# A change to a kernel

A Trainium2 kernel in Tile. Each change is traced through the code before it is run; then its result is given, and at the end why.

## The inputs

From the reference program:

~~~python
D_MODEL = 1024
BATCH = 1
SEQ = 512
DEPTH = 2
GROUP_WIDTH = D_MODEL // 4
D_MIX = 4 * GROUP_WIDTH
EPS = 1e-6
GLA_HEADS = 4
GLA_DK = GROUP_WIDTH // (2 * GLA_HEADS)
GLA_DV = GROUP_WIDTH // GLA_HEADS
GLA_GATE_RANK = 16
GLA_GATE_NORM = 16.0
GLA_CHUNK = 64
DIFF_HEADS = 4
DIFF_DH = GROUP_WIDTH // (2 * DIFF_HEADS)
DIFF_DV = 2 * DIFF_DH
DIFF_BLOCK = 128
ROPE_THETA = 10000.0
S5_CH = 16
S5_GROUPS = GROUP_WIDTH // S5_CH
S5_STATE = 64
LRU_WIDTH = GROUP_WIDTH
LRU_BLOCKS = 4
LRU_BLOCK = LRU_WIDTH // LRU_BLOCKS
LRU_CONV = 4
LRU_C = 8.0
D_FF = 4 * D_MODEL
SPLITS = (GLA_HEADS * GLA_DK, GLA_HEADS * GLA_DK, GLA_HEADS * GLA_DV, GLA_GATE_RANK, GLA_HEADS * GLA_DV,
          DIFF_HEADS * 2 * DIFF_DH, DIFF_HEADS * 2 * DIFF_DH, DIFF_HEADS * DIFF_DV,
          GROUP_WIDTH,
          LRU_WIDTH, LRU_WIDTH)
D_IN = sum(SPLITS)
kernel_name = "hybrid_parallel_gla_diff_s5_rglru"
_first_inputs = setup_inputs
_narrow_inputs = setup_inputs
~~~

## The kernel

This version passes the check below. Parts that the changes do not touch are left out, as marked.

~~~python
import math
from contextlib import ExitStack
import numpy as np
import concourse.bass as bass
import concourse.tile as tile
from concourse import mybir
from concourse._compat import with_exitstack
F32 = mybir.dt.float32
F32R = mybir.dt.float32r
BF16 = mybir.dt.bfloat16
I32 = mybir.dt.int32
AF = mybir.ActivationFunctionType
# ... lines 13 to 15 left out
P = 128
T = 512
# ... lines 18 to 22 left out
        return E.tiny.tile([P, n], F32, tag=f"{tag}{s}", name=f"{tag}{s}")
# ... lines 24 to 45 left out
        return E.tiny.tile([P, n], F32, tag=f"{tag}{s}", name=f"{tag}{s}")
# ... lines 47 to 80 left out
C_ID, C_COS, C_SIN, C_CM, C_GM, C_GI, C_BO, C_N = 0, 128, 640, 1152, 1280, 1408, 1536, 1544
def host_consts():
# ... lines 83 to 85 left out
    ang = (np.arange(T, dtype=np.float32)[:, None] * inv[None, :]).astype(np.float32)
    p = np.arange(P)
    sgn = np.where((p % 32) < 16, -1.0, 1.0)
    c[:, C_COS:C_COS + T] = np.cos(ang.astype(np.float64)).astype(np.float32).T[p % 16]
    c[:, C_SIN:C_SIN + T] = np.sin(ang.astype(np.float64)).astype(np.float32).T[p % 16] * sgn[:, None]
# ... lines 91 to 101 left out
def hybrid_trunk(ctx, tc, I, out, consts):
    nc = tc.nc
    E = Env()
    E.nc, E.tc = nc, tc
    v, act, pool, pe, sync = nc.vector, nc.scalar, nc.gpsimd, nc.tensor, nc.sync
    cp = ctx.enter_context(tc.tile_pool(name="cp", bufs=1))
    wp = ctx.enter_context(tc.tile_pool(name="wp", bufs=1))
    sp = ctx.enter_context(tc.tile_pool(name="sp", bufs=1))
    E.tiny = ctx.enter_context(tc.tile_pool(name="tiny", bufs=1))
    psg = ctx.enter_context(tc.tile_pool(name="psg", bufs=1, space=PSUM))
    E.psm = ctx.enter_context(tc.tile_pool(name="psm", bufs=4, space=PSUM))
    uid = [0]
# ... lines 114 to 134 stand in the diff
        pool.memset(t[:, 0:P], 0.0)
    def add_rows(key, ap, rows, width, col=0, st=0):
        sync.dma_start(stage[st][fill[st]:fill[st] + rows, col:col + width], ap)
        PVI[key] = st * P + fill[st]
        fill[st] += rows
    for k in ("ln_mix_pre", "ln_mix_post", "ln_ffn_pre", "ln_ffn_post"):
# ... lines 141 to 145 left out
    for k in ("gla_norm", "diff_norm"):
        sync.dma_start(stage[0][fill[0]:fill[0] + 2, 0:64], I[k])
        add_rows(k, I[k], 2, 64, col=64)
    for k in ("s5_a_re", "s5_a_im"):
        add_rows(k, I[k].rearrange("l (j g) s -> (l j) (g s)", g=2), 16, P, st=1)
    for k in ("diff_lq1", "diff_lk1", "diff_lq2", "diff_lk2"):
        add_rows(k, I[k], 2, 32, st=1)
    lsx = cp.tile([P, 16], F32, name="lsx")
    pool.memset(lsx, 0.0)
    sync.dma_start(lsx[0:2, :], I["s5_log_step"].rearrange("l (j g) -> g (l j)", g=2))
    sync.dma_start(C[:, P:], consts[:, P:])
    ident = C[:, C_ID:C_ID + P]
    E.ident = ident
    specs = []
    def add_w(ap, kc, c0):
        specs.append(ap[kc * P:(kc + 4) * P, c0:c0 + 256].rearrange("(k p) c -> p k c", p=P))
# ... lines 162 to 164 left out
    def w_load(upto):
        while pos[0] <= min(upto, len(specs) - 1):
            i = pos[0]
            raws[i] = wp.tile([P, 4, 256], F32, tag="raw", name=f"raw{i}", bufs=NRAW)
            sync.dma_start(raws[i], specs[i])
            pos[0] += 1
    def w_split(upto):
        while pos[1] <= min(upto, len(specs) - 1):
            i = pos[1]
            w_load(i)
            h = wp.tile([P, 4, 256], F32R, tag="wh", name=f"wh{i}", bufs=NSPL)
            lo = wp.tile([P, 4, 256], F32R, tag="wl", name=f"wl{i}", bufs=NSPL)
            act.copy(h, raws[i])
            v.tensor_tensor(lo, raws[i], h.bitcast(F32), ALU.subtract)
            splits[i] = (h, lo)
            del raws[i]
            pos[1] += 1
    def w_get(i):
        w_split(i + 1)
        w_load(i + NRAW)
        return splits[i]
    def mm3(ps, wh, wl, xh, xl, first, last):
        pe.matmul(ps, wh, xh, start=first, stop=False)
        pe.matmul(ps, wh, xl, start=False, stop=False)
        pe.matmul(ps, wl, xh, start=False, stop=last)
    def gemm_T(wids, xs, consume, korder=False, m0=0):
        ps = {}
# ... lines 192 to 194 left out
        for kh in range(2):
            if korder and kh == 0:
                W = [w_get(w[kh]) for w in wids]
                for k in range(4):
                    for ct in range(len(wids)):
                        for mm in range(2):
                            cs = slice(mm * P, mm * P + P)
# ... lines 202 to 204 left out
            else:
                for ct in range(len(wids)):
                    W = w_get(wids[ct][kh])
                    for mm in range(2):
                        for k in range(4):
                            cs = slice(mm * P, mm * P + P)
# ... lines 211 to 216 left out
    def gemm_tok(wids, xs, consume):
        W = [w_get(wids[0]), w_get(wids[1])]
        for b2 in range(2):
            ps = pg()
            for bb in range(2):
                b = 2 * b2 + bb
                o = ps[:, bb * 256:bb * 256 + 256]
                ts_ = slice(b * P, b * P + P)
                for kk in range(8):
                    h, lo = W[kk // 4]
                    k = kk % 4
                    pe.matmul(o, xs[kk][0][:, ts_], h[:, k, :], start=kk == 0, stop=False)
                    pe.matmul(o, xs[kk][1][:, ts_], h[:, k, :], start=False, stop=False)
# ... lines 230 to 237 stand in the diff
        else:
            act.activation(h, src, AF.Copy, scale=scale)
            v.scalar_tensor_tensor(lo, src, scale, h.bitcast(F32), ALU.mult, ALU.subtract)
        return h, lo
# ... lines 242 to 254 left out
    class SumSq:
        def __init__(self):
            self.acc = None
        def add(self, src):
            sq = w2("sq")
            act.activation(sq, src, AF.Square)
            if self.acc is None:
                self.acc = sq
            else:
                v.tensor_tensor(self.acc, self.acc, sq, ALU.add)
        def tok(self):
            ps = psm()
            for b in range(4):
                pe.matmul(ps[:, b:b + 1], self.acc[:, b * P:b * P + P], C[:, C_BO + 6:C_BO + 7],
                          start=True, stop=True)
            return ps[:, 0:4]
    def bcast_tok(col4):
        ps = psm()
        for b in range(4):
            pe.matmul(ps[:, b * P:b * P + P], col4[:, b:b + 1].to_broadcast([P, P]), ident,
                      start=True, stop=True)
        return ps
    PV = cp.tile([P, 2 * P], F32, name="PV")
    for s in range(2):
        ps = psm()
        pe.transpose(ps[:, 0:P], stage[s][:, 0:P], ident)
        act.copy(PV[:, s * P:s * P + P], ps[:, 0:P])
    def pv(key, l, n, c=0, w=1):
        i = PVI[key] + l * n + c
        return PV[:, i:i + w]
    ps_ls = psm()
    pe.matmul(ps_ls[:, 0:16], C[:, C_GI:C_GI + P], lsx, start=True, stop=True)
    ls_sb = cp.tile([P, 16], F32, name="ls_sb")
    v.tensor_copy(ls_sb, ps_ls[:, 0:16])
    cmask = cp.tile([P, P], BF16, name="cmask")
    identb = cp.tile([P, P], BF16, name="identb")
    gmask = cp.tile([P, P], mybir.dt.uint8, name="gmask")
    rst = cp.tile([P, 512], F32, name="rst")
    def setup_small():
        pool.tensor_copy(cmask, C[:, C_CM:C_CM + P])
        pool.tensor_copy(identb, ident)
        pool.tensor_copy(gmask, C[:, C_GM:C_GM + P])
        pool.memset(rst, 1.0)
        pool.memset(rst.rearrange("p (c t) -> p c t", t=64)[:, :, 0:1], 0.0)
        lam = pv("lru_lambda", 0, 2, 0, 4)
        na, t, s, s2, p = (small(4, f"sf{i}", 1) for i in range(5))
        v.scalar_tensor_tensor(na, lam, -1.0, lam, ALU.mult, ALU.min)
        _, ex = tiny_exp(E, v, na, "el", 4)
# ... lines 303 to 311 left out
        spos = cp.tile([P, 4], F32, name="spos")
        sneg = cp.tile([P, 4], F32, name="sneg")
# ... lines 314 to 316 left out
        E.spos, E.sneg = spos, sneg
        pr = cp.tile([P, 4], F32, name="lampr")
        v.tensor_tensor(pr[:, 0:2], pv("diff_lq1", 0, 1, 0, 2), pv("diff_lk1", 0, 1, 0, 2), ALU.mult)
        v.tensor_tensor(pr[:, 2:4], pv("diff_lq2", 0, 1, 0, 2), pv("diff_lk2", 0, 1, 0, 2), ALU.mult)
        ps = psm()
        pe.matmul(ps[:, 0:4], C[:, C_BO + 6:C_BO + 7].to_broadcast([P, P]), pr, start=True, stop=True)
        sm = small(4, "lams", 1)
        v.tensor_copy(sm, ps[:, 0:4])
        _, ex = tiny_exp(E, v, sm, "el", 4)
        E.lamv = []
        E.dn = []
        for l in range(NL):
            lv = cp.tile([P, 2], F32, name=f"lamv{l}")
            v.memset(lv[:, 0:1], 1.0)
            v.scalar_tensor_tensor(lv[:, 1:2], ex[:, 2 + l:3 + l], LAM_INIT[l], ex[:, l:l + 1],
                                   ALU.subtract, ALU.subtract)
            E.lamv.append(lv)
            dn = cp.tile([P, 1], F32, name=f"dn{l}")
# ... lines 335 to 352 stand in the diff
        yield
        are, aim, ls = pv("s5_a_re", l, 8, 0, 8), pv("s5_a_im", l, 8, 0, 8), ls_sb[:, 8 * l:8 * l + 8]
        tt = v.tensor_tensor
        n = 8
        def t8(s, w=1):
            return E.tiny.tile([P, w * n], F32, tag=f"sp_{s}", name=nm(s))
        _, step = tiny_exp(E, v, ls, "ea", n)
# ... lines 360 to 363 left out
        em, mag = tiny_exp(E, v, z, "eb", 2 * n)
# ... lines 365 to 371 left out
        cmw, snw = tiny_cis(E, v, phi, "ci", 8 * n)
        csw = t8("cs", 8)
        v.tensor_scalar(csw, cmw, 1.0, None, ALU.add)
        cm, sn = cmw[:, 0:8], snw[:, 0:8]
        yield
        nr, ni, ar = t8("nr"), t8("ni"), t8("ar")
        v.scalar_tensor_tensor(nr, em, 1.0, cm, ALU.add, ALU.mult)
        tt(nr, nr, em, ALU.add)
        tt(ni, mag, sn, ALU.mult)
        v.tensor_scalar(ar, nr, 1.0, None, ALU.add)
        den, t1, cr, ci = t8("den"), t8("t1"), t8("cr"), t8("ci")
# ... lines 383 to 386 left out
        tt(cr, nr, are, ALU.mult)
        tt(t1, ni, aim, ALU.mult)
        tt(cr, cr, t1, ALU.add)
        tt(cr, cr, den, ALU.mult)
        tt(ci, ni, are, ALU.mult)
        tt(t1, nr, aim, ALU.mult)
        tt(ci, ci, t1, ALU.subtract)
        tt(ci, ci, den, ALU.mult)
        yield
        g = E.prep_eng
        def bc(x, m, j=slice(0, 8)):
# ... lines 398 to 457 stand in the diff
                ps = psm()
                for j in range(4):
                    pe.transpose(ps[:, j * 128:j * 128 + 128], bx[c][h][:, j * 128:j * 128 + 128], ident)
                act.copy(S["G"][c][h], ps)
                yield
        for h in range(2):
            pool.memset(S["M"][h], 0.0)
            ps = psm()
            for jj in range(4):
                j = 4 * h + jj
# ... lines 468 to 478 stand in the diff
                            pe.matmul(ps[32 * s:32 * s + 32, q0 + 32:q0 + 32 + m],
                                      bx[c][h][:, jj * 128 + 96:jj * 128 + 128],
                                      S["CA"][c][h][:, jj * 128:jj * 128 + m],
                                      start=c == 0, stop=c == 1, tile_position=(0, 32 * s))
            for s in range(4):
                ps_ = slice(32 * s, 32 * s + 32)
                act.copy(S["M"][h][ps_].rearrange("p (j c) -> p j c", j=4)[:, :, 32 * s:128],
                         ps[ps_].rearrange("p (j c) -> p j c", j=4)[:, :, 32 * s:128])
            yield
        for h in range(2):
            js = slice(4 * h, 4 * h + 4)
            ct, st, rc = (S[k][h].rearrange("p (j c) -> p j c", j=4) for k in ("COS", "SIN", "RC"))
            pool.memset(ct[:, :, 0:1], 1.0)
            pool.memset(st[:, :, 0:1], 0.0)
            for e in range(7):
                m = 1 << e
                wr, wi = (w[:, 8 * e + 8:8 * e + 16] for w in (csw, snw))
                cmul(ct[:, :, m:2 * m], st[:, :, m:2 * m], ct[:, :, 0:m], st[:, :, 0:m],
                     bc(wr, m, js), bc(wi, m, js), 4, m)
                yield
            pool.tensor_copy(rc, bc(m4, 128, js))
            pool.memset(rc[:, :, 0:1], 0.0)
            yield
    def s5_gen(l, u):
        S = E.S[l]
        dcol = pv("s5_d", l, 2, 0, 2)
        wgt = w2("wglu")
        wg = [wgt[:, 256 * k:256 * k + 256] for k in range(2)]
        for k in range(2):
            sync.dma_start(wg[k], I["s5_w_glu"][l, k * P:k * P + P, :])
        u4 = []
        for a in range(2):
            ps = psm()
            for jj in range(4):
                for s in range(4):
                    pe.matmul(ps[32 * s:32 * s + 32, jj * 128:jj * 128 + 128],
                              ident[:, 32 * jj:32 * jj + 32], u[a][:, s::4],
                              start=True, stop=True, tile_position=(0, 32 * s))
            t = w2("u4")
            act.copy(t, ps)
            u4.append(t)
        yield
        X = [[None, None], [None, None]]
        for a in range(2):
            pvv = [psm(), psm()]
            for c in range(2):
                for jj in range(4):
                    cs = slice(jj * 128, jj * 128 + 128)
                    pe.matmul(pvv[c][:, cs], S["G"][c][a][:, cs], u4[a][:, cs], start=True, stop=True)
            yield
            ct, st, rc = S["COS"][a], S["SIN"][a], S["RC"][a]
            t1, t2, t3, t4 = (w2("st") for _ in range(4))
            v.tensor_tensor(t1, pvv[0], ct, ALU.mult)
            v.tensor_tensor(t4, pvv[0], st, ALU.mult)
            v.tensor_tensor(t2, pvv[1], st, ALU.mult)
# ... lines 534 to 541 left out
            for c in range(2):
                q1, q2, xo = w2("q"), w2("q"), w2("X")
                xv = xo.rearrange("p (j c) -> p j c", j=4)
                pool.memset(xv[:, :, 0:1], 0.0)
                v.tensor_tensor(q1, zr, ct if c == 0 else st, ALU.mult)
                v.tensor_tensor(q2, zi, st if c == 0 else ct, ALU.mult)
                a1, a2 = (x.rearrange("p (j c) -> p j c", j=4)[:, :, 0:127] for x in (q1, q2))
                v.tensor_tensor(xv[:, :, 1:128], a1, a2, ALU.subtract if c == 0 else ALU.add)
                X[a][c] = xo
                yield
        yg = []
        for a in range(2):
            ps = psm()
            for s in range(4):
                for mm in range(3):
                    for jj in range(4):
                        if mm == 0:
                            lhs = S["M"][a][:, jj * 128 + 32 * s:jj * 128 + 32 * s + 32]
                            rhs = u4[a][:, jj * 128:jj * 128 + 128]
                        else:
                            lhs = S["CA"][mm - 1][a][:, jj * 128 + 32 * s:jj * 128 + 32 * s + 32]
                            rhs = X[a][mm - 1][:, jj * 128:jj * 128 + 128]
                        pe.matmul(ps[32 * jj:32 * jj + 32, s::4], lhs, rhs,
                                  start=mm == 0, stop=mm == 2, tile_position=(0, 32 * jj))
# ... lines 566 to 570 left out
            yg.append(t)
            yield
        for m in range(2):
            ps = psm()
            for k in range(2):
                pe.matmul(ps, wg[k][:, m * P:m * P + P], yg[k], start=k == 0, stop=k == 1)
            sg = w2("sg")
            act.activation(sg, ps, AF.Sigmoid, bias=pv("s5_b_glu", l, 2, m))
            o = w2("o")
            v.tensor_tensor(o, yg[m], sg, ALU.mult)
            E.mix[4 + m] = hl(o)
            yield
    def lru_gen(l, xr, gt):
# ... lines 584 to 592 left out
        for a in range(2):
            xc = w2("xc")
            cw = [pv("lru_conv_w", l, 8, 2 * t + a) for t in range(4)]
            v.tensor_scalar(xc, xr[a], cw[3], pv("lru_conv_b", l, 2, a), ALU.mult, ALU.add)
            for t in (2, 1, 0):
                s = 3 - t
                v.scalar_tensor_tensor(xc[:, s:512], xr[a][:, 0:512 - s], cw[t], xc[:, s:512], ALU.mult, ALU.add)
# ... lines 600 to 604 left out
            act.activation(r, pr, AF.Sigmoid, bias=pv("lru_b_a", l, 2, a))
            act.activation(i, pi, AF.Sigmoid, bias=pv("lru_b_x", l, 2, a))
            th = w2("th")
            act.activation(th, r, AF.Tanh, scale=E.spos[:, 2 * l + a:2 * l + a + 1])
            v.tensor_tensor(i, i, xc, ALU.mult)
            sets.append((r, i, th))
            yield
        As = []
        for a in range(2):
            r, i, th = sets[a]
            at = w2("a")
            act.activation(at, r, AF.Exp, scale=E.sneg[:, 2 * l + a:2 * l + a + 1])
            As.append(at)
# ... lines 618 to 625 left out
        for a in range(2):
# ... lines 627 to 629 left out
            h = w2("hh")
# ... lines 631 to 633 left out
        for a in range(2):
            gg = w2("gg")
            act.activation(gg, gt[a], AF.Gelu_apprx_tanh)
            o = w2("o")
# ... lines 638 to 648 stand in the diff
                pe.matmul(pst[:, 4 * b + 2 * a:4 * b + 2 * a + 2], sq[:, b * P:b * P + P],
                          C[:, C_BO:C_BO + 2], start=True, stop=True)
            og.append(t)
        yield
        ms = small(16, "ms")
        v.tensor_scalar(ms, pst[:, 0:16], 1.0 / 64, EPS, ALU.mult, ALU.add)
        rs = rsqrt(ms, 16)
        yield
        for a in range(2):
            ps = psm()
            for b in range(4):
                for hh in range(2):
                    c = 4 * b + 2 * a + hh
# ... lines 662 to 668 stand in the diff
            else:
                src = og[a]
            v.tensor_tensor(o, src, ps, ALU.mult)
# ... lines 672 to 698 stand in the diff
        v.tensor_tensor(kst.rearrange("p (c t) -> p c t", t=64), kd.rearrange("p (c t) -> p c t", t=64),
                        dec.to_broadcast([P, 8, 64]), ALU.mult)
# ... lines 701 to 707 stand in the diff
        for b in range(4):
# ... lines 709 to 715 stand in the diff
            kt.append(t)
        yield
        pkv = psm()
        for c in range(7):
            b, e = c // 2, c % 2
            for h in range(4):
# ... lines 722 to 728 stand in the diff
                                   eb[:, c * 64 + 63:c * 64 + 64], pkv[:, c * 64:c * 64 + 64],
                                   ALU.mult, ALU.add)
        yield
        ams = []
        for b in range(4):
            ps = psm()
# ... lines 735 to 741 stand in the diff
                              ps.rearrange("p (h i) -> p h i", h=4))
            ams.append(am)
            yield
        po = [psm(), psm()]
        for b in range(4):
            bs = slice(b * P, b * P + P)
            for hh in range(2):
                for a in range(2):
                    h = 2 * a + hh
                    pe.matmul(po[a][64 * hh:64 * hh + 64, bs], vt[b][:, 64 * h:64 * h + 64],
                              ams[b][:, h * P:h * P + P], start=True, stop=False, tile_position=(0, 64 * hh),
                              skip_group_check=True)
            for e in range(2):
# ... lines 755 to 757 left out
                cs = slice(c * 64, c * 64 + 64)
                for hh in range(2):
                    for a in range(2):
                        pe.matmul(po[a][64 * hh:64 * hh + 64, cs], St[:, c * 64 - 64:c * 64],
# ... lines 762 to 768 stand in the diff
        v.tensor_tensor(t, x, cosr, ALU.mult)
        v.tensor_tensor(sh, sh, sinr, ALU.mult)
# ... lines 771 to 795 stand in the diff
                    pp, mx = [], small(2, "mx")
                    sm = small(2, "sum")
                    nb = small(2, "nb")
                    for c in range(2):
                        ps = psm()
                        pe.matmul(ps[:, 0:n], qz[2 * hh + c][:, i * P:i * P + P], kr[:, 0:n],
                                  start=True, stop=False, skip_group_check=True)
                        pe.matmul(ps[:, i * P:n], identb, cmask, start=False, stop=True, skip_group_check=True)
                        v.reduce_max(mx[:, c:c + 1], ps[:, 0:n], axis=AX.X)
                        pp.append(ps)
                    v.tensor_scalar(nb, mx, -sc, None, ALU.mult)
                    pr = []
                    for c in range(2):
                        p = w2("p")
                        act.activation(p[:, 0:n], pp[c][:, 0:n], AF.Exp, bias=nb[:, c:c + 1], scale=sc,
                                       accum_out=sm[:, c:c + 1])
                        pr.append(p)
# ... lines 813 to 818 left out
                    v.scalar_tensor_tensor(w[:, 0:n], pr[0][:, 0:n], rr[:, 0:1], pr[1][:, 0:n], ALU.mult, ALU.add)
                    pt = psm()
                    for kb in range(i + 1):
# ... lines 822 to 843 stand in the diff
    def advance(n):
        for _ in range(n):
            if not bgs:
                return
            g = bgs.pop(0)
            try:
                next(g)
                bgs.append(g)
            except StopIteration:
                pass
    def run(gen, rate):
        acc = 0.0
        for _ in gen:
# ... lines 857 to 860 left out
    def drain():
        while bgs:
            advance(1)
    COL = dict(gqk=0, gv=256, gog=528, dq=784, dk=1040, dv=1296, u=1552, rx=1808, rg=2064)
    order_in = [ORDER0, ORDER1]
    WID = {}
    for l in range(NL):
        for name in order_in[l]:
            if name == "glr":
# ... lines 870 to 877 left out
        for qd in range(4):
            if qd == 0:
                for g2 in range(2):
# ... lines 881 to 884 left out
                    WID[l, "f1", qd, g2] = [(ids[ct, 0], ids[ct, 1]) for ct in range(2)]
            else:
                for ct in range(4):
                    WID[l, "f1", qd, ct] = [tuple(add_w(I["ffn_w1"][l], 4 * kh, 1024 * qd + 256 * ct)
                                                  for kh in range(2))]
            for ct in range(4):
                WID[l, "f2", qd, ct] = [tuple(add_w(I["ffn_w2"][l], 8 * qd + 4 * kh, 256 * ct)
                                              for kh in range(2))]
# ... lines 893 to 898 stand in the diff
            act.activation(junk, xin[b][h], AF.Square, accum_out=ssq8[:, 2 * b + h:2 * b + h + 1])
    for c in range(8):
# ... lines 901 to 909 stand in the diff
    v.tensor_scalar(ms, ms, 1.0 / D, EPS, ALU.mult, ALU.add)
    rtok = rsqrt(ms, 4)
    rtok_keep = cp.tile([P, 4], F32, name="rtok0")
# ... lines 913 to 915 left out
    def post_norm(l, gkey, fscale, chunks, ssq, g2key, l2, last):
# ... lines 917 to 930 left out
            sc = s2
        bcp = bcast_tok(sc)
        nss = SumSq()
# ... lines 934 to 945 stand in the diff
        ms = small(4, "ms4")
        v.tensor_scalar(ms, pst, 1.0 / D, EPS, ALU.mult, ALU.add)
        y = rsqrt(ms, 4)
        keep = small(4, "rkeep")
        v.tensor_copy(keep, y)
        return keep
    for l in range(NL):
# ... lines 953 to 984 stand in the diff
            return f
        def glr_gen():
# ... lines 987 to 993 stand in the diff
                act.copy(w[:, :, 0:16], rv[:, 4 * kh:4 * kh + 4])
                v.tensor_tensor(w[:, :, 16:32], rv[:, 4 * kh:4 * kh + 4], w[:, :, 0:16].bitcast(F32), ALU.subtract)
            ps = pg()
            for kk in range(8):
# ... lines 998 to 1004 stand in the diff
        started = set()
        def maybe_start():
            def have(*ks):
                return all(k in done for k in ks)
            if "s5" not in started and have("u"):
                started.add("s5")
                bgs.append(s5_gen(l, st["u"]))
            if "lru" not in started and have("rx", "rg"):
                started.add("lru")
# ... lines 1014 to 1020 stand in the diff
        if l == 0:
            for _ in s5_prep_gen(0):
                pass
        done = set()
        for i, name in enumerate(order_in[l]):
            if name == "glr":
                g = glr_gen()
# ... lines 1028 to 1034 stand in the diff
            maybe_start()
        drain()
        assert len(E.mix) == 8, E.mix.keys()
        ssq = SumSq()
        M = [None] * 8
        def ev_out(m, ps):
            t = w2("m")
            act.copy(t, ps)
            M[m] = t
            ssq.add(ps)
        mx = [E.mix[k] for k in range(8)]
# ... lines 1046 to 1051 stand in the diff
        if l + 1 < NL:
            bgs.append(s5_prep_gen(l + 1))
        for qd in range(4):
            SQ = [None] * 8
            def ev_relu(m, ps):
# ... lines 1057 to 1063 stand in the diff
            else:
                for ct in range(4):
# ... lines 1066 to 1075 stand in the diff
                        ssq.add(o)
# ... lines 1077 to 1082 stand in the diff
    for c in range(8):
        ps = psm()
        for b in range(4):
            pe.transpose(ps[:, b * P:b * P + P], X[c][:, b * P:b * P + P], ident)
        o = w2("out")
# ... lines 1088 to 1094 stand in the diff
_INS = ["x", "ln_mix_pre", "ln_mix_post", "ln_ffn_pre", "ln_ffn_post", "w_in", "w_out",
        "gla_w_gate", "gla_b_gate", "gla_norm", "diff_lq1", "diff_lk1", "diff_lq2", "diff_lk2", "diff_norm",
        "s5_log_step", "s5_a_re", "s5_a_im", "s5_b_re", "s5_b_im", "s5_c_re", "s5_c_im",
# ... lines 1098 to 1100 left out
def kernel(**inputs):
    import concourse.bacc as bacc
    from concourse.bass_utils import run_bass_kernel_spmd
# ... lines 1104 to 1111 left out
    out = nc.dram_tensor("out_x", (1, T, D), F32, kind="ExternalOutput").ap()
# ... lines 1113 to 1116 left out
~~~

## The check

Each version is built for the chip and then run in the instruction-level simulator with its race detector on. The run must end, and the outputs must be finite and agree with the reference within bounds. A version can fail by a data race, a semaphore race, a deadlock, NaN or inf, wrong values, a read of memory that it has not written, or a refusal by the build. The simulator fills memory that was never written with NaN and refuses most reads of bytes that still belong to an earlier tile. Tile gives a tile its slot at its first write; tiles of one tag take their slots in the order in which the code first writes them, while other ready work may be reordered; a deadlock over slots is found when the kernel is built.

## Change 1, to the kernel above

~~~diff
--- before.py
+++ after.py
@@ -114,21 +114,24 @@
     def nm(s):
         uid[0] += 1
         return f"{s}_{uid[0]}"
-    def w2(s="w", dt=F32):
-        return sp.tile([P, 512], dt, tag="w2", name=nm(s), bufs=NW2)
+    def alloc(tag):
+        return lambda s="w", dt=F32: sp.tile([P, 512], dt, tag=tag, name=nm(s), bufs=SLOTS[tag])
+    wx, wb, wa, wq = alloc("x"), alloc("b"), alloc("a"), alloc("p")
+    w2 = wb
     def psm():
         return E.psm.tile([P, 512], F32, tag="m", name=nm("pm"))
     def pg():
         return psg.tile([P, 512], F32, tag="g", name=nm("pg"), bufs=4)
     def small(n, s="sm", bufs=2, dt=F32):
         return E.tiny.tile([P, n], dt, tag=f"{s}{n}", name=nm(s), bufs=bufs)
+    dp = ctx.enter_context(tc.tile_pool(name="dp", bufs=1, space=bass.MemoryType.DRAM))
     xin = [[w2("xin") for _ in range(2)] for _ in range(4)]
     C = cp.tile([P, C_N], F32, name="C")
     sync.dma_start(C[:, 0:P], consts[:, 0:P])
     for b in range(4):
         for h in range(2):
             sync.dma_start(xin[b][h], I["x"][0, b * P:b * P + P, h * 512:h * 512 + 512])
-    stage = [w2("stg") for _ in range(2)]
+    stage = [wq("stg") for _ in range(2)]
     PVI = {}
     fill = [0, 0]
     for t in stage:
@@ -230,8 +233,8 @@
                     pe.matmul(o, xs[kk][0][:, ts_], lo[:, k, :], start=False, stop=kk == 7)
                 consume(b, o)
                 yield
-    def hl(src, scale=None):
-        h, lo = w2("h", F32R), w2("l", F32R)
+    def hl(src, scale=None, w=wx):
+        h, lo = w("h", F32R), w("l", F32R)
         if scale is None:
             act.copy(h, src)
             v.tensor_tensor(lo, src, h.bitcast(F32), ALU.subtract)
@@ -335,18 +338,17 @@
             v.tensor_scalar(dn, pv("diff_norm", l, 1), 1.0 - LAM_INIT[l], None, ALU.mult)
             E.dn.append(dn)
     def s5_prep_gen(l):
-        S = dict(G=[[w2("G") for _ in range(2)] for _ in range(2)], M=[w2("M") for _ in range(2)],
-                 CA=[[w2("CA") for _ in range(2)] for _ in range(2)],
-                 COS=[w2("COS") for _ in range(2)], SIN=[w2("SIN") for _ in range(2)],
-                 RC=[w2("RC") for _ in range(2)])
+        S = dict(G=[[wa("G") for _ in range(2)] for _ in range(2)], M=[wa("M") for _ in range(2)],
+                 CA=[[wa("CA") for _ in range(2)] for _ in range(2)],
+                 COS=[wa("COS") for _ in range(2)], SIN=[wa("SIN") for _ in range(2)],
+                 RC=[wa("RC") for _ in range(2)])
         E.S[l] = S
-        brt, bit = w2("br"), w2("bi")
-        br, bi = (t[:, 0:128].rearrange("p (j h) -> p j h", h=16) for t in (brt, bit))
-        cn = [w2("cn") for _ in range(2)]
+        bt, cnt = wq("br"), [wq("cn") for _ in range(2)]
+        br, bi = (bt[:, 128 * i:128 * i + 128].rearrange("p (j h) -> p j h", h=16) for i in range(2))
         for t, k in ((br, "s5_b_re"), (bi, "s5_b_im")):
             for g in range(2):
                 sync.dma_start(t[64 * g:64 * g + 64], I[k][l].rearrange("(j g) p h -> g p j h", g=2)[g])
-        for t, k in zip(cn, ("s5_c_re", "s5_c_im")):
+        for t, k in zip(cnt, ("s5_c_re", "s5_c_im")):
             tv = t[:, 0:256].rearrange("p (a d s) -> p a d s", a=2, d=2)
             for dd in range(2):
                 sync.dma_start(tv[:, :, dd], I[k][l].rearrange("(a g) q s -> (g q) a s", a=2))
@@ -398,60 +400,59 @@
             y = x[:, j]
             return y.unsqueeze(2).to_broadcast([P, y.shape[1], m])
         def cmul(o_r, o_i, a_r, a_i, w_r, w_i, j, m):
-            xa, xb = (w2("cm")[:, 0:j * m].rearrange("p (j m) -> p j m", m=m) for _ in range(2))
+            xa, xb = (wq("cm")[:, 0:j * m].rearrange("p (j m) -> p j m", m=m) for _ in range(2))
             g.tensor_tensor(xa, a_r, w_r, ALU.mult)
             g.tensor_tensor(xb, a_i, w_i, ALU.mult)
             g.tensor_tensor(o_r, xa, xb, ALU.subtract)
-            ya, yb = (w2("cm")[:, 0:j * m].rearrange("p (j m) -> p j m", m=m) for _ in range(2))
-            g.tensor_tensor(ya, a_r, w_i, ALU.mult)
-            g.tensor_tensor(yb, a_i, w_r, ALU.mult)
-            g.tensor_tensor(o_i, ya, yb, ALU.add)
-        bx = [[w2("bx") for _ in range(2)] for _ in range(2)]
-        bd = [w2("bd").rearrange("p (i j h) -> p i j h", i=4, h=16) for _ in range(2)]
-        for c in range(2):
-            for h in range(2):
-                pool.memset(bx[c][h], 0.0)
-        cmul(bd[0][:, 3], bd[1][:, 3], br, bi, bc(cr, 16), bc(ci, 16), 8, 16)
-        for i in (2, 1, 0):
-            cmul(bd[0][:, i], bd[1][:, i], bd[0][:, i + 1], bd[1][:, i + 1], bc(ar, 16), bc(ni, 16), 8, 16)
-            yield
-        for c in range(2):
-            for h in range(2):
-                for gi in range(2):
-                    ps_ = slice(64 * gi, 64 * gi + 64)
-                    o = bx[c][h][ps_].rearrange("p (j i r) -> p i j r", j=4, i=4)[:, :, :, 16 * gi:16 * gi + 16]
-                    pool.tensor_copy(o, bd[c][ps_, :, 4 * h:4 * h + 4])
-        yield
-        cd0 = [w2("cd0")[:, 0:128].rearrange("p (j q) -> p j q", q=16) for _ in range(2)]
-        cd = [w2("cd").rearrange("p (i j q) -> p i j q", i=4, q=16) for _ in range(2)]
-        ca0 = [w2("ca0") for _ in range(2)]
-        for c in range(2):
-            pool.memset(ca0[c][:, 0:256], 0.0)
-            for h in range(2):
-                pool.memset(S["CA"][c][h], 0.0)
+            g.tensor_tensor(xa, a_r, w_i, ALU.mult)
+            g.tensor_tensor(xb, a_i, w_r, ALU.mult)
+            g.tensor_tensor(o_i, xa, xb, ALU.add)
+        cdt = wq("cd0")
+        cd0 = [cdt[:, 128 * c:128 * c + 128].rearrange("p (j q) -> p j q", q=16) for c in range(2)]
         for c in range(2):
             ps = psm()
             for a in range(2):
-                pe.transpose(ps[:, a * 128:a * 128 + 128], cn[c][:, a * 128:a * 128 + 128], ident)
+                pe.transpose(ps[:, a * 128:a * 128 + 128], cnt[c][:, a * 128:a * 128 + 128], ident)
             for gi in range(2):
                 ps_ = slice(64 * gi, 64 * gi + 64)
                 sv = ps[ps_, 0:256].rearrange("p (j g q) -> p j g q", g=2, q=16)[:, :, gi, :]
                 act.activation(cd0[c][ps_], sv, AF.Copy, scale=1.0 if c == 0 else -1.0)
             yield
+        cd = [wq("cd").rearrange("p (i j q) -> p i j q", i=4, q=16) for _ in range(2)]
+        for c in range(2):
+            for h in range(2):
+                pool.memset(S["CA"][c][h], 0.0)
         nai = t8("nai")
         v.tensor_scalar(nai, ni, -1.0, None, ALU.mult)
         for i in range(4):
             s0, s1 = (cd0[0], cd0[1]) if i == 0 else (cd[0][:, i - 1], cd[1][:, i - 1])
             cmul(cd[0][:, i], cd[1][:, i], s0, s1, bc(ar, 16), bc(nai, 16), 8, 16)
             yield
+        cat = wq("ca0")
+        ca0 = [cat[:, 256 * c:256 * c + 256] for c in range(2)]
+        pool.memset(cat, 0.0)
         for c in range(2):
             for gi in range(2):
                 ps_ = slice(64 * gi, 64 * gi + 64)
-                o = ca0[c][ps_, 0:256].rearrange("p (j q) -> p j q", q=32)[:, :, 16 * gi:16 * gi + 16]
+                o = ca0[c][ps_].rearrange("p (j q) -> p j q", q=32)[:, :, 16 * gi:16 * gi + 16]
                 pool.tensor_copy(o, cd0[c][ps_])
                 for h in range(2):
                     o = S["CA"][c][h][ps_].rearrange("p (j i q) -> p i j q", j=4, i=4)[:, :, :, 16 * gi:16 * gi + 16]
                     pool.tensor_copy(o, cd[c][ps_, :, 4 * h:4 * h + 4])
+        yield
+        bd = [wq("bd").rearrange("p (i j h) -> p i j h", i=4, h=16) for _ in range(2)]
+        cmul(bd[0][:, 3], bd[1][:, 3], br, bi, bc(cr, 16), bc(ci, 16), 8, 16)
+        for i in (2, 1, 0):
+            cmul(bd[0][:, i], bd[1][:, i], bd[0][:, i + 1], bd[1][:, i + 1], bc(ar, 16), bc(ni, 16), 8, 16)
+            yield
+        bx = [[wq("bx") for _ in range(2)] for _ in range(2)]
+        for c in range(2):
+            for h in range(2):
+                pool.memset(bx[c][h], 0.0)
+                for gi in range(2):
+                    ps_ = slice(64 * gi, 64 * gi + 64)
+                    o = bx[c][h][ps_].rearrange("p (j i r) -> p i j r", j=4, i=4)[:, :, :, 16 * gi:16 * gi + 16]
+                    pool.tensor_copy(o, bd[c][ps_, :, 4 * h:4 * h + 4])
         yield
         for c in range(2):
             for h in range(2):
@@ -468,11 +469,10 @@
                 for s in range(4):
                     q0 = jj * 128 + 32 * s
                     for c in range(2):
-                        for sp_ in range(4 - s, 4) if False else [s]:
-                            pe.matmul(ps[32 * sp_:32 * sp_ + 32, q0:q0 + 32],
-                                      bx[c][h][:, jj * 128 + 96:jj * 128 + 128],
-                                      ca0[c][:, 32 * j:32 * j + 32],
-                                      start=c == 0, stop=c == 1, tile_position=(0, 32 * sp_))
+                        pe.matmul(ps[32 * s:32 * s + 32, q0:q0 + 32],
+                                  bx[c][h][:, jj * 128 + 96:jj * 128 + 128],
+                                  ca0[c][:, 32 * j:32 * j + 32],
+                                  start=c == 0, stop=c == 1, tile_position=(0, 32 * s))
                     if s < 3:
                         m = 32 * (3 - s)
                         for c in range(2):
@@ -638,11 +638,11 @@
             v.tensor_tensor(o, sets[a], gg, ALU.mult)
             E.mix[6 + a] = hl(o)
             yield
-    def head_norm(l, po, g, extra, mixbase):
+    def head_norm(l, po, g, extra, mixbase, w):
         pst = psm()
         og = []
         for a in range(2):
-            t, sq = w2("og"), w2("sq")
+            t, sq = w("og"), w("sq")
             act.activation(t, po[a], AF.Copy, scale=g)
             act.activation(sq, po[a], AF.Square)
             for b in range(4):
@@ -662,7 +662,7 @@
                     pe.matmul(ps[64 * hh:64 * hh + 64, b * P:b * P + P],
                               rs[:, c:c + 1].to_broadcast([P, 64]), ident,
                               start=True, stop=True, tile_position=(0, 64 * hh))
-            o = w2("o")
+            o = w("o")
             if extra is not None:
                 v.tensor_tensor(extra[a], extra[a], og[a], ALU.mult)
                 src = extra[a]
@@ -672,27 +672,27 @@
             E.mix[mixbase + a] = hl(o)
             yield
     def gla_gen(l, q, k, glr, og, vt):
-        wg = w2("wgate")[:, 0:P]
+        wg = wa("wgate")[:, 0:P]
         pool.memset(wg, 0.0)
         for r in range(2):
             sync.dma_start(wg[16 * r:16 * r + 16, :], I["gla_w_gate"][l])
         bg_ = pv("gla_b_gate", l, 1)
         ps = psm()
         pe.matmul(ps, wg, glr, start=True, stop=True)
-        ab, mn = w2("ab"), w2("mn")
+        ab, mn = wa("ab"), wa("mn")
         act.activation(ab, ps, AF.Abs, bias=bg_)
         v.tensor_scalar(mn, ps, bg_, 0.0, ALU.add, ALU.min)
         act.activation(ab, ab, AF.Exp, scale=-1.0)
         act.activation(ab, ab, AF.Ln, bias=1.0)
         yield
         v.tensor_tensor(mn, mn, ab, ALU.subtract)
-        bcum = w2("bcum")
+        bcum = wa("bcum")
         v.tensor_tensor_scan(bcum, rst, mn, 0.0, ALU.mult, ALU.add)
-        eb, enb = w2("eb"), w2("enb")
+        eb, enb = wa("eb"), wa("enb")
         act.activation(eb, bcum, AF.Exp, scale=1.0 / 16)
         act.activation(enb, bcum, AF.Exp, scale=-1.0 / 16)
         yield
-        qd, kd, kst = w2("qd"), w2("kd"), w2("kst")
+        qd, kd, kst = wa("qd"), wa("kd"), wa("kst")
         v.scalar_tensor_tensor(qd, q, 32 ** -0.5, eb, ALU.mult, ALU.mult)
         v.tensor_tensor(kd, k, enb, ALU.mult)
         dec = eb.rearrange("p (c t) -> p c t", t=64)[:, :, 63:64]
@@ -701,7 +701,7 @@
         yield
         qz = []
         for h in range(4):
-            t = w2("qz")
+            t = wa("qz")
             v.tensor_scalar(t, qd, C[:, C_BO + 2 + h:C_BO + 3 + h], None, ALU.mult)
             qz.append(t)
         pt = psm()
@@ -709,7 +709,7 @@
             pe.transpose(pt[:, b * P:b * P + P], kst[:, b * P:b * P + P], ident)
         kt = []
         for e in range(2):
-            t = w2("kt")
+            t = wa("kt")
             o = 1 - e
             pool.memset(t[64 * o:64 * o + 64], 0.0)
             act.copy(t[64 * e:64 * e + 64], pt[64 * e:64 * e + 64])
@@ -722,7 +722,7 @@
                 pe.matmul(pkv[32 * h:32 * h + 32, c * 64:c * 64 + 64],
                           kt[e][:, b * P + 32 * h:b * P + 32 * h + 32], vt[b][:, 64 * h:64 * h + 64],
                           start=True, stop=True, tile_position=(0, 32 * h))
-        St = w2("S")
+        St = wa("S")
         v.tensor_copy(St[:, 0:64], pkv[:, 0:64])
         for c in range(1, 7):
             v.scalar_tensor_tensor(St[:, c * 64:c * 64 + 64], St[:, c * 64 - 64:c * 64],
@@ -735,7 +735,7 @@
             bs = slice(b * P, b * P + P)
             for h in range(4):
                 pe.matmul(ps[:, h * P:h * P + P], kd[:, bs], qz[h][:, bs], start=True, stop=True)
-            am = w2("am")
+            am = wa("am")
             pool.memset(am, 0.0)
             v.copy_predicated(am.rearrange("p (h i) -> p h i", h=4),
                               gmask.unsqueeze(1).to_broadcast([P, 4, P]),
@@ -762,7 +762,7 @@
                                   qz[2 * a + hh][:, cs], start=False, stop=e == 1,
                                   tile_position=(0, 64 * hh), skip_group_check=True)
             yield
-        yield from head_norm(l, po, pv("gla_norm", l, 1), og, 0)
+        yield from head_norm(l, po, pv("gla_norm", l, 1), og, 0, wa)
     def rope(x, cosr, sinr):
         sh, t = w2("sh"), w2("t")
         v.stream_shuffle(sh, x, [(i + 16) % 32 for i in range(32)])
@@ -771,25 +771,20 @@
         o = w2("ro")
         v.tensor_tensor(o, t, sh, ALU.add)
         return o
-    def diff_gen(l, qraw, kraw, vt, rbc):
-        cosr, sinr = w2("cosr"), w2("sinr")
-        v.tensor_tensor(cosr, C[:, C_COS:C_COS + T], rbc, ALU.mult)
-        v.tensor_tensor(sinr, C[:, C_SIN:C_SIN + T], rbc, ALU.mult)
-        yield
+    def diff_gen(l, qs, ks, vt):
         sc = 32 ** -0.5
         po = []
         for a in range(2):
-            qr = rope(qraw[a], cosr, sinr)
-            yield
-            kr = rope(kraw[a], cosr, sinr)
-            yield
+            qr, kr = qs[a], ks[a]
             qz = []
             for m in range(4):
                 t = w2("qz")
                 v.tensor_scalar(t, qr, C[:, C_BO + 2 + m:C_BO + 3 + m], None, ALU.mult)
                 qz.append(t)
             yield
-            wT = [[w2("wT") for _ in range(4)] for _ in range(2)]
+            tA, tB, tC = [w2("wT"), w2("wT")], [w2("wT"), w2("wT")], w2("wT")
+            wT = [[tA[hh], tB[hh][:, 0:384], tC[:, 256 * hh:256 * hh + 256], tB[hh][:, 384:512]]
+                  for hh in range(2)]
             for i in range(4):
                 n = (i + 1) * P
                 for hh in range(2):
@@ -822,22 +817,22 @@
                         pe.transpose(pt[:, kb * P:kb * P + P], w[:, kb * P:kb * P + P], ident)
                     for kb in range(i + 1):
                         if kb % 2 == 0:
-                            act.copy(wT[hh][kb][:, i * P:i * P + P], pt[:, kb * P:kb * P + P])
+                            act.copy(wT[hh][kb][:, (i - kb) * P:(i - kb) * P + P], pt[:, kb * P:kb * P + P])
                         else:
-                            v.tensor_copy(wT[hh][kb][:, i * P:i * P + P], pt[:, kb * P:kb * P + P])
+                            v.tensor_copy(wT[hh][kb][:, (i - kb) * P:(i - kb) * P + P], pt[:, kb * P:kb * P + P])
                     yield
             ps = psm()
             for kb in range(4):
                 for hh in range(2):
                     h = 2 * a + hh
                     pe.matmul(ps[64 * hh:64 * hh + 64, kb * P:512], vt[kb][:, 64 * h:64 * h + 64],
-                              wT[hh][kb][:, kb * P:512], start=kb == 0, stop=kb == 3,
+                              wT[hh][kb], start=kb == 0, stop=kb == 3,
                               tile_position=(0, 64 * hh), skip_group_check=True)
             t = w2("po")
             act.copy(t, ps)
             po.append(t)
             yield
-        yield from head_norm(l, po, E.dn[l], None, 2)
+        yield from head_norm(l, po, E.dn[l], None, 2, w2)
     E.S, E.mix = {}, {}
     E.prep_eng = v
     bgs = []
@@ -893,6 +888,14 @@
     w_load(NRAW - 1)
     ssq8 = small(8, "ssq8", 1)
     X, XG = [None] * 8, [None] * 8
+    XD = [None] * 8
+    def spill(c, xn):
+        XD[c] = dp.tile([P, T], F32, tag=f"xd{c}", name=nm("xd"), bufs=2)
+        sync.dma_start(XD[c], xn)
+    def reload():
+        for c in range(8):
+            X[c] = w2("xr")
+            sync.dma_start(X[c], XD[c])
     for b in range(4):
         for h in range(2):
             junk = w2("junk")
@@ -901,9 +904,10 @@
         ps = psm()
         for b in range(4):
             pe.transpose(ps[:, b * P:b * P + P], xin[b][c // 4][:, (c % 4) * P:(c % 4) * P + P], ident)
-        X[c] = w2("x")
-        v.tensor_copy(X[c], ps)
-        XG[c] = hl(X[c], pv("ln_mix_pre", 0, 8, c))
+        xn = w2("x")
+        v.tensor_copy(xn, ps)
+        XG[c] = hl(xn, pv("ln_mix_pre", 0, 8, c))
+        spill(c, xn)
     ms = small(4, "ms4")
     s8 = ssq8.rearrange("p (b h) -> p b h", h=2)
     v.tensor_tensor(ms, s8[:, :, 0], s8[:, :, 1], ALU.add)
@@ -934,12 +938,11 @@
         for c in range(8):
             t = w2("t")
             v.scalar_tensor_tensor(t, chunks[c], pv(gkey, l, 8, c), bcp, ALU.mult, ALU.mult)
-            xn = w2("x")
-            v.tensor_tensor(xn, X[c], t, ALU.add)
-            X[c] = xn
+            v.tensor_tensor(X[c], X[c], t, ALU.add)
             if not last:
-                XG[c] = hl(xn, pv(g2key, l2, 8, c))
-                nss.add(xn)
+                XG[c] = hl(X[c], pv(g2key, l2, 8, c))
+                nss.add(X[c])
+                spill(c, X[c])
         if last:
             return None
         pst = nss.tok()
@@ -953,32 +956,35 @@
         E.mix = {}
         st = {}
         rb = bcast_tok(rtok)
-        rbc = w2("rbc")
+        rbc = cp.tile([P, T], F32, tag="rbc", name=nm("rbc"))
         act.copy(rbc, rb)
+        st["cosr"], st["sinr"] = wb("cosr"), wb("sinr")
+        v.tensor_tensor(st["cosr"], C[:, C_COS:C_COS + T], rbc, ALU.mult)
+        v.tensor_tensor(st["sinr"], C[:, C_SIN:C_SIN + T], rbc, ALU.mult)
         def ev_mul(key):
             st[key] = [None, None]
+            w = wa if key == "gqk" else wb
             def f(m, ps):
-                t = w2(key)
+                t = w(key)
                 v.tensor_tensor(t, ps, rbc, ALU.mult)
                 st[key][m] = t
             return f
-        def ev_raw(key):
+        def ev_rope(key):
             st[key] = [None, None]
             def f(m, ps):
-                t = w2(key)
-                act.copy(t, ps)
-                st[key][m] = t
+                st[key][m] = rope(ps, st["cosr"], st["sinr"])
             return f
         def ev_silu(key):
             st[key] = [None, None]
             def f(m, ps):
-                t = w2(key)
+                t = wa(key)
                 v.tensor_tensor(t, ps, rbc, ALU.mult)
                 act.activation(t, t, AF.Silu)
                 st[key][m] = t
             return f
         def ev_tok(key):
-            tl = [w2(key), w2(key)]
+            w = wa if key == "gv" else wb
+            tl = [w(key), w(key)]
             st[key] = [tl[b // 2][:, (b % 2) * 256:(b % 2) * 256 + 256] for b in range(4)]
             def f(b, o):
                 act.activation(st[key][b], o, AF.Copy, scale=rtok[:, b:b + 1])
@@ -987,7 +993,7 @@
             raw = small(128, "glrw", 1)
             rv = raw.rearrange("p (k c) -> p k c", k=8)
             sync.dma_start(rv, I["w_in"][l, :, 512:528].rearrange("(k p) c -> p k c", p=P))
-            wz = [w2("wz", F32R) for _ in range(2)]
+            wz = [wa("wz", F32R) for _ in range(2)]
             for kh in range(2):
                 w = wz[kh].rearrange("p (k c) -> p k c", k=4)
                 act.activation(wz[kh], C[:, C_COS:C_COS + T], AF.Copy, scale=0.0)
@@ -998,7 +1004,7 @@
                 for e in range(2):
                     pe.matmul(ps, wz[kk // 4][:, (kk % 4) * P:(kk % 4) * P + P], XG[kk][e],
                               start=kk == 0 and e == 0, stop=kk == 7 and e == 1)
-            t = w2("glr")
+            t = wa("glr")
             v.tensor_tensor(t, ps, rbc, ALU.mult)
             st["glr"] = t
             yield
@@ -1014,7 +1020,7 @@
                 bgs.append(lru_gen(l, st["rx"], st["rg"]))
             if "diff" not in started and have("dq", "dk", "dv"):
                 started.add("diff")
-                bgs.append(diff_gen(l, st["dq"], st["dk"], st["dv"], rbc))
+                bgs.append(diff_gen(l, st["dq"], st["dk"], st["dv"]))
             if "gla" not in started and have("gqk", "gv", "glr", "gog"):
                 started.add("gla")
                 bgs.append(gla_gen(l, st["gqk"][0], st["gqk"][1], st["glr"], st["gog"], st["gv"]))
@@ -1028,7 +1034,7 @@
             elif name in ("gv", "dv"):
                 g = gemm_tok(WID[l, name], XG, ev_tok(name))
             else:
-                ev = ev_raw if name in ("dq", "dk") else ev_silu if name == "gog" else ev_mul
+                ev = ev_rope if name in ("dq", "dk") else ev_silu if name == "gog" else ev_mul
                 g = gemm_T([tuple(WID[l, name])], XG, ev(name), korder=(i == 0))
             run(g, RATE_IN)
             done.add(name)
@@ -1046,6 +1052,7 @@
         for g2 in range(2):
             for _ in gemm_T(WID[l, "out", g2], mx, ev_out, korder=(g2 == 0), m0=4 * g2):
                 pass
+        reload()
         rtok = post_norm(l, "ln_mix_post", None, M, ssq, "ln_ffn_pre", l, False)
         F = [None] * 8
         ssq = SumSq()
@@ -1057,7 +1064,7 @@
                 r, s = w2("r"), w2("s")
                 act.activation(r, ps, AF.Relu)
                 v.tensor_tensor(s, r, r, ALU.mult)
-                SQ[m] = hl(s)
+                SQ[m] = hl(s, w=wb)
             if qd == 0:
                 for g2 in range(2):
                     run(gemm_T(WID[l, "f1", qd, g2], XG, ev_relu, korder=(g2 == 0), m0=4 * g2), 0.5)
@@ -1066,10 +1073,10 @@
                     run(gemm_T(WID[l, "f1", qd, ct], XG, ev_relu, m0=2 * ct), 0.5)
             def ev_f2(m, ps):
                 if qd == 0:
-                    F[m] = w2("f")
+                    F[m] = wx("f")
                     act.copy(F[m], ps)
                 else:
-                    o = F[m] if qd < 3 else w2("f")
+                    o = F[m] if qd < 3 else wx("f")
                     v.tensor_tensor(o, F[m], ps, ALU.add)
                     F[m] = o
                     if qd == 3:
@@ -1077,6 +1084,7 @@
             for ct in range(4):
                 run(gemm_T(WID[l, "f2", qd, ct], SQ, ev_f2, korder=(ct == 0), m0=2 * ct), 0.5)
         drain()
+        reload()
         last = l + 1 == NL
         rtok = post_norm(l, "ln_ffn_post", rtok, F, ssq, None if last else "ln_mix_pre",
                          None if last else l + 1, last)
@@ -1088,7 +1096,8 @@
         (act.copy if c % 2 else v.tensor_copy)(o, ps)
         sync.dma_start(out[0, :, c * P:c * P + P].rearrange("(b p) f -> p b f", p=P),
                        o.rearrange("p (b f) -> p b f", b=4))
-NW2, NRAW, NSPL = 70, 4, 3
+SLOTS = dict(x=24, b=27, a=16, p=8)
+NRAW, NSPL = 3, 3
 RATE_IN = 6.0
 ORDER0 = ["dq", "dk", "dv", "rx", "rg", "u", "gqk", "glr", "gog", "gv"]
 ORDER1 = ["u", "rx", "rg", "dq", "dk", "dv", "gqk", "glr", "gog", "gv"]
~~~

### Trace

1. Hunks in order.
- Tag "w2" (70 slots) becomes tags x, b, a, p; DRAM pool `dp` added; `stage` moves to p.
- `hl` takes an allocator, default `wx`.
- `s5_prep_gen`: 14 S tiles move to a, scratch to p, C part before B part, `cmul` uses 2 tiles, a dummy loop goes.
- `head_norm` takes an allocator; the tiles `gla_gen` allocates move to a.
- `diff_gen`: rope moves out, `wT` packed into 5 tiles.
- `spill`/`reload` carry X through DRAM; `post_norm` updates X in place.
- `rbc` moves to `cp`; `ev_rope` reads PSUM; gqk, gog, gv, wz, glr move to a.
- `SQ` to b, `F` to x; `SLOTS = dict(x=24, b=27, a=16, p=8)`; NRAW 4 to 3.

2. Space per partition. Old: 70 × 2 KiB = 140 KiB plus raw 4 × 4 KiB = 156 KiB. New: 75 × 2 = 150, raw 12, `rbc` 2: 164 KiB. Growth is 8 KiB. The `tiny` tiles are partly left out, so the total cannot be formed.

3. Tag x in the mixer. XG holds 16. `E.mix` needs 8 × 2 = 16 more, and only 8 are free until XG dies at the end of the "gv" gemm. In ORDER0, diff (4 tiles), lru (4) and s5 (4) start before that end; gla starts after it. Can a ninth mix tile be blocked while gemms remain? Its `act.copy(h, src)` would wait for XG, and the gemms depend on `act.copy(h, raws[i])`. Tile may move other ready work ahead, and `raws` splitting uses tags wh/wl, so the gemms can go on while their psum evacuations find slots in a or b. The question stays open and depends on those tags.

4. Tag x in the FFN. XG 16 + F 8 = 24. At `qd == 3`, `o = wx("f")` is a new tile. XG's last reader is f1 of qd 3, which precedes f2 of qd 3, so 16 slots are free. In layer 0's `ln_ffn_post` pass, F 8 + new XG 16 = 24 fits exactly.

5. Tag a, 16 slots. S for layer 0 is 4 G + 2 M + 4 CA + 2 COS + 2 SIN + 2 RC = 16 tiles, not 14 as step 1 said. They fill the tag. They are released only by `s5_gen`. In ORDER0 "u" comes before "gqk", so `s5_gen` starts first, but its yields interleave with the gqk gemm. The first `wa("gqk")` write waits for an S tile. `S["G"][c][0]` dies after the first matmuls of `s5_gen`, which need `u4` (b) and psm. Those come before any a tile in dependency, so the wait is resolvable if b has room.

6. Tag a inside gla, after S has died. Inputs: gqk 2, wz 2 (dead after glr), glr 1, gog 2, gv 2, so 7 live. Trace:
- `wg` 8; after the matmul `wg` and `glr` die: 6.
- `ab`, `mn` 8; `ab` dies; `bcum` 8, `mn` dies: 7.
- `eb`, `enb` 9; `bcum` dies: 8.
- `qd` 9, q dies 8; `kd` 9, k and `enb` die 7; `kst` 8. Live: gog 2, gv 2, eb, qd, kd, kst.
- `qz` ×4: 12; `qd` dies: 11. `kst` dies after the transposes: 10.
- `kt` ×2: 12, dead after `pkv`: 10. `St` 11; `eb` dies: 10.
- `am` ×4: 14, `kd` dies after the last. In `head_norm` only gog remains.
The peak is about 14, within 16.

7. Tag a in the FFN. `s5_prep_gen(1)` needs 16 slots; every gla tile is dead once the out gemm has its mix. In layer 1 "u" is first, which repeats step 5 with more slack.

8. Tag p, 8 slots. `bt`, `cnt` ×2 = 3 (`stage` ×2 dies after the PV transposes). `cdt` 4; `cnt` dies: 2. `cd` ×2 and cm ×2: 6. `cat` after the cmuls: bt, cdt, cd ×2, cat = 5; the copies release cdt and cd: bt, cat. `bd` ×2 + cm ×2 = 6. Then `bt` is dead: at most cat, bd ×2, bx ×4 = 7. The later `cmul` for COS/SIN needs 2, with bx and cat dying at the M matmuls. It fits.

9. Names. `cnt` is written by DMA in columns 0:256, and the transposes read those. `cmul` reuses `xa`, `xb` after `o_r` is written; outputs never alias inputs (`bd[:, i]` from `i + 1`, `m:2m` from `0:m`). `cat` is fully memset before the copies.

10. `wT` packing. Block kb holds columns for i = kb..3, width (4 − kb) × 128: 512, 384, 256, 128. The slices are `tA` 512, `tB[:, 0:384]`, `tC` 256, `tB[:, 384:512]`. Writes at `(i - kb) * P` cover each fully: kb = 1 gets offsets 0, 128, 256; kb = 3 gets 0. The matmul output `kb * P:512` matches each width.

11. `ev_rope`. `rope(ps, ...)` runs `v.stream_shuffle(sh, x, ...)` and `v.tensor_tensor(t, x, cosr, ...)` with x in PSUM. The Trainium skill, VectorE: DVE Perf Modes, lists STREAM_SHUFFLE at 1× with a PSUM operand, so it is legal; each instruction has one PSUM input. The maths is unchanged, since `cosr` still carries `rbc`.

12. Tag b in the layer 0 mixer. At diff start: cosr/sinr dead, q 2, k 2, dv 2 = 6. In the attention loop: qz 4, wT 5, p 2, w 1 gives 18, less `qs[0]` = 17. Diff has 40 yields and shares `advance` at 6 steps per gemm yield. `gemm_T` yields are left out. Meanwhile rx 2, rg 2, u 2 arrive: 23. lru adds xc, r, i, th per half, keeping 3 each, so 6 to 8 more, less rx. s5 adds wglu 1, u4 2, st 4, q/X up to 6. If all three overlap in code order, the live count goes over 27. First writes of a tag follow code order, so a tile written while 27 are live, whose holders are released only by work needing later b tiles, blocks for ever. With four yields per gemm, diff gets 24 steps in rx and 24 in rg and is finished before lru starts; lru then runs alone during u. That would fit for layer 0.

13. Tag b in layer 1. Order u, rx, rg, dq, dk, dv. `cosr`/`sinr` hold 2 until dk. s5 and lru overlap with rope temporaries (3 per call): roughly 2 + 13 + 10 + 5 = 30 in full overlap. The left-out lines 534 to 541 and 618 to 633 decide the exact count.

14. Tag b around `post_norm`. M 8 + `sq` + reload 8 + `t` = about 19. In the FFN, X is spilled; SQ 16 + r, s 2 + accumulators 2 = 20, with the next quarter's SQ written after f2 in code order. `spill` precedes each `reload`, and Tile tracks the DRAM tiles. The last pass skips `spill` and outputs from the updated X.

15. Weighing. No wrong index, unwritten read or illegal operand was found. Tags a, p and x fit in the traced phases, with a exactly full. The open risk is slot exhaustion: b drops to 27 under overlapping generators (steps 12, 13), and blocked a and x writes (steps 3, 5) hold pg banks and b tiles while waiting. With 12 early mix tiles against 8 free x slots, the `o` tiles stay held in b. A build-time slot deadlock is forecast as the likeliest first failure; space refusal ranks second.

Verdict before the run: it deadlocks (chance of passing: 40 in 100).

### Result

The version passed the check.

## Why change 1 passed

A near version deadlocked:

~~~text
DeadlockException: Deadlock detected!
Tile glrw_1339_7554 (needed by I-7555, InstDMACopy from kernel.py::998) is waiting for a slot of tag 'glrw128' of pool 'tiny' (bufs=1); all of that tag's slots are held by glrw_530_2397.
Tile bd_113_548 (needed by I-558, InstTensorTensor from kernel.py::407) is waiting for a slot of tag 'p' of pool 'sp' (bufs=8); all of that tag's slots are held by bi_96_414, br_95_413, bx_109_544, bx_110_545, bx_111_546, bx_112_547, cm_115_554, cm_116_555.
[cut]
~~~

From that version to this one (the hunks that bear on the fault; 2 others are left out):

~~~diff
--- before.py
+++ after.py
@@ -344,11 +344,10 @@
                  RC=[wa("RC") for _ in range(2)])
         E.S[l] = S
-        brt, bit = wq("br"), wq("bi")
-        br, bi = (t[:, 0:128].rearrange("p (j h) -> p j h", h=16) for t in (brt, bit))
-        cn = [wq("cn") for _ in range(2)]
+        bt, cnt = wq("br"), [wq("cn") for _ in range(2)]
+        br, bi = (bt[:, 128 * i:128 * i + 128].rearrange("p (j h) -> p j h", h=16) for i in range(2))
         for t, k in ((br, "s5_b_re"), (bi, "s5_b_im")):
             for g in range(2):
                 sync.dma_start(t[64 * g:64 * g + 64], I[k][l].rearrange("(j g) p h -> g p j h", g=2)[g])
-        for t, k in zip(cn, ("s5_c_re", "s5_c_im")):
+        for t, k in zip(cnt, ("s5_c_re", "s5_c_im")):
             tv = t[:, 0:256].rearrange("p (a d s) -> p a d s", a=2, d=2)
             for dd in range(2):
@@ -406,35 +405,13 @@
             g.tensor_tensor(xb, a_i, w_i, ALU.mult)
             g.tensor_tensor(o_r, xa, xb, ALU.subtract)
-            ya, yb = (wq("cm")[:, 0:j * m].rearrange("p (j m) -> p j m", m=m) for _ in range(2))
-            g.tensor_tensor(ya, a_r, w_i, ALU.mult)
-            g.tensor_tensor(yb, a_i, w_r, ALU.mult)
-            g.tensor_tensor(o_i, ya, yb, ALU.add)
-        bx = [[wq("bx") for _ in range(2)] for _ in range(2)]
-        bd = [wq("bd").rearrange("p (i j h) -> p i j h", i=4, h=16) for _ in range(2)]
-        for c in range(2):
-            for h in range(2):
-                pool.memset(bx[c][h], 0.0)
-        cmul(bd[0][:, 3], bd[1][:, 3], br, bi, bc(cr, 16), bc(ci, 16), 8, 16)
-        for i in (2, 1, 0):
-            cmul(bd[0][:, i], bd[1][:, i], bd[0][:, i + 1], bd[1][:, i + 1], bc(ar, 16), bc(ni, 16), 8, 16)
-            yield
-        for c in range(2):
-            for h in range(2):
-                for gi in range(2):
-                    ps_ = slice(64 * gi, 64 * gi + 64)
-                    o = bx[c][h][ps_].rearrange("p (j i r) -> p i j r", j=4, i=4)[:, :, :, 16 * gi:16 * gi + 16]
-                    pool.tensor_copy(o, bd[c][ps_, :, 4 * h:4 * h + 4])
-        yield
-        cd0 = [wq("cd0")[:, 0:128].rearrange("p (j q) -> p j q", q=16) for _ in range(2)]
-        cd = [wq("cd").rearrange("p (i j q) -> p i j q", i=4, q=16) for _ in range(2)]
-        ca0 = [wq("ca0") for _ in range(2)]
-        for c in range(2):
-            pool.memset(ca0[c][:, 0:256], 0.0)
-            for h in range(2):
-                pool.memset(S["CA"][c][h], 0.0)
+            g.tensor_tensor(xa, a_r, w_i, ALU.mult)
+            g.tensor_tensor(xb, a_i, w_r, ALU.mult)
+            g.tensor_tensor(o_i, xa, xb, ALU.add)
+        cdt = wq("cd0")
+        cd0 = [cdt[:, 128 * c:128 * c + 128].rearrange("p (j q) -> p j q", q=16) for c in range(2)]
         for c in range(2):
             ps = psm()
             for a in range(2):
-                pe.transpose(ps[:, a * 128:a * 128 + 128], cn[c][:, a * 128:a * 128 + 128], ident)
+                pe.transpose(ps[:, a * 128:a * 128 + 128], cnt[c][:, a * 128:a * 128 + 128], ident)
             for gi in range(2):
                 ps_ = slice(64 * gi, 64 * gi + 64)
@@ -448,12 +429,29 @@
             cmul(cd[0][:, i], cd[1][:, i], s0, s1, bc(ar, 16), bc(nai, 16), 8, 16)
             yield
+        cat = wq("ca0")
+        ca0 = [cat[:, 256 * c:256 * c + 256] for c in range(2)]
+        pool.memset(cat, 0.0)
         for c in range(2):
             for gi in range(2):
                 ps_ = slice(64 * gi, 64 * gi + 64)
-                o = ca0[c][ps_, 0:256].rearrange("p (j q) -> p j q", q=32)[:, :, 16 * gi:16 * gi + 16]
+                o = ca0[c][ps_].rearrange("p (j q) -> p j q", q=32)[:, :, 16 * gi:16 * gi + 16]
                 pool.tensor_copy(o, cd0[c][ps_])
                 for h in range(2):
                     o = S["CA"][c][h][ps_].rearrange("p (j i q) -> p i j q", j=4, i=4)[:, :, :, 16 * gi:16 * gi + 16]
                     pool.tensor_copy(o, cd[c][ps_, :, 4 * h:4 * h + 4])
+        yield
+        bd = [wq("bd").rearrange("p (i j h) -> p i j h", i=4, h=16) for _ in range(2)]
+        cmul(bd[0][:, 3], bd[1][:, 3], br, bi, bc(cr, 16), bc(ci, 16), 8, 16)
+        for i in (2, 1, 0):
+            cmul(bd[0][:, i], bd[1][:, i], bd[0][:, i + 1], bd[1][:, i + 1], bc(ar, 16), bc(ni, 16), 8, 16)
+            yield
+        bx = [[wq("bx") for _ in range(2)] for _ in range(2)]
+        for c in range(2):
+            for h in range(2):
+                pool.memset(bx[c][h], 0.0)
+                for gi in range(2):
+                    ps_ = slice(64 * gi, 64 * gi + 64)
+                    o = bx[c][h][ps_].rearrange("p (j i r) -> p i j r", j=4, i=4)[:, :, :, 16 * gi:16 * gi + 16]
+                    pool.tensor_copy(o, bd[c][ps_, :, 4 * h:4 * h + 4])
         yield
         for c in range(2):
~~~

The count that separates the two versions is tag p in `s5_prep_gen`, with 8 slots. The rule comes from the check's description: a tile takes its slot at its first write, and the tiles of one tag are first written in code order.

In the near version the four `bx` memsets came before the first `cmul`, and `br` and `bi` were separate tiles. The message lists the holders: `br_95_413`, `bi_96_414`, four `bx` and two `cm`, which makes 8. `bd_113_548` needed a ninth slot for `g.tensor_tensor(o_r, xa, xb, ALU.subtract)`. None of the eight could be released first. That instruction itself reads both `cm` tiles, `bx` is filled from `bd`, and `br`/`bi` are still read for `ya` and `yb`, which come later in the tag's order. The `glrw128` wait is likely downstream of this cycle. The build gave no program.

This version writes `pool.memset(bx[c][h], 0.0)` after all the `bd` products, puts `br` and `bi` in one tile `bt`, and reuses `xa` and `xb`. At the first `bd` product the live tiles are `bt`, `cat`, two `cm` and two `bd`, 6 in all. At the `bx` copies they are at most `cat`, two `bd` and four `bx`, 7 in all. The build found no cycle in tags x, a or b. The chip: not run.

The trace in hindsight. Step 8 counted tag p correctly. Step 15 forecast deadlock from an overlap it never established. Step 13 says "roughly 2 + 13 + 10 + 5 = 30 in full overlap", without the yield count that step 12 used to clear layer 0. In `ORDER1`, `s5_gen` starts after "u" and runs alone through the "rx" and "rg" gemms. `lru_gen` and `rope` begin only after them. `s5_gen` prints 11 yields and `RATE_IN = 6.0`, so on step 12's assumption s5 has likely ended by then.

Step 15's "the `o` tiles stay held in b" is overstated. Twelve mix tiles against 8 free x slots block at most two `hl` calls, so at most two `o` tiles are held. The gemms that remain (gqk, glr, gog, gv) evacuate into tag a. They need 9 slots of a, and the printed reads of the G, M and CA tiles, 10 in all, come before the `hl` calls of `s5_gen`. That lets XG die without a new x tile, which answers step 3 as long as `s5_gen` finds its b tiles. Step 1's 14 S tiles was corrected to 16 in step 5.

To carry over. Forecast deadlock only where every holder of a full tag needs, directly or through other full tags, the blocked tile, or a later tile of that tag, before it can be released. Forecast deadlock only where every holder of a full tag needs the blocked tile, or a later tile of that tag, before it can be released.
